# A change to a kernel

A Trainium2 kernel in raw Bass. Each change is traced through the code before it is run; then its result is given, and at the end why.

## The inputs

From the reference program:

~~~python
D_MODEL = 2048
BATCH = 1
SEQ = 256
DEPTH = 1
DEC_BATCH = 8
DEC_SEQ = 16
PAST_LEN = 256
CHUNK = 64
SWA_WIDTH = D_MODEL // 2
GLA_WIDTH = D_MODEL - SWA_WIDTH
SWA_HEAD_DIM = 64
SWA_HEADS = SWA_WIDTH // SWA_HEAD_DIM
SWA_KV_HEADS = max(1, SWA_HEADS // 8)
SWA_GROUP = SWA_HEADS // SWA_KV_HEADS
WINDOW = 128
WINDOW_CHUNKS = WINDOW // CHUNK
BAND = (WINDOW_CHUNKS + 1) * CHUNK
GLA_HEADS = 4
GLA_DV = GLA_WIDTH // GLA_HEADS
GLA_DK = GLA_DV // 2
GLA_GATE_RANK = 16
GLA_GATE_NORM = 16.0
GLA_BLOCK = 16
N_GROUPS = 4
EXPERTS_PER_GROUP = 8
N_EXPERTS = N_GROUPS * EXPERTS_PER_GROUP
TOP_K = 2
EXPERT_HIDDEN = D_MODEL // 4
MOE_BLOCK = 128
N_MOD = 6
EPS = 1e-6
NEG_INF = -1e30
IN_SIZES = (SWA_HEADS * SWA_HEAD_DIM, SWA_KV_HEADS * SWA_HEAD_DIM, SWA_KV_HEADS * SWA_HEAD_DIM,
            GLA_HEADS * GLA_DK, GLA_HEADS * GLA_DK, GLA_HEADS * GLA_DV, GLA_HEADS * GLA_DV,
            GLA_GATE_RANK)
D_IN = sum(IN_SIZES)
~~~

The reference program's inputs, by name, type and shape:

~~~text
x_prompt: float32 [1, 256, 2048]
x_sample: float32 [8, 16, 2048]
cache_swa_k: float32 [1, 8, 128, 2, 64]
cache_swa_v: float32 [1, 8, 128, 2, 64]
state_gla: float32 [1, 8, 4, 128, 256]
c_prompt: float32 [1, 2048]
c_sample: float32 [8, 2048]
g_mix_norm: float32 [1, 2048]
g_ffn_norm: float32 [1, 2048]
w_ada: float32 [1, 2048, 12288]
b_ada: float32 [1, 12288]
w_in: float32 [1, 2048, 4368]
attn_sinks: float32 [1, 16]
w_gla_gate: float32 [1, 16, 512]
b_gla_gate: float32 [1, 512]
g_gla_norm: float32 [1, 256]
w_out: float32 [1, 2048, 2048]
w_router_group: float32 [1, 2048, 4]
b_router_group: float32 [1, 4]
w_router_expert: float32 [1, 2048, 32]
b_router_expert: float32 [1, 32]
w_expert_gate: float32 [1, 32, 2048, 512]
w_expert_up: float32 [1, 32, 2048, 512]
w_expert_down: float32 [1, 32, 512, 2048]
g_final: float32 [2048]
~~~

## The kernel

This version passes the check below. Parts that the changes do not touch are left out, as marked.

~~~python
from contextlib import ExitStack
import concourse.bass as bass
from concourse import mybir
from concourse.alu_op_type import AluOpType as ALU
ACT = mybir.ActivationFunctionType
AX = mybir.AxisListType
F32 = mybir.dt.float32
I32 = mybir.dt.int32
U32 = mybir.dt.uint32
P = 128
D = 2048
KC = D // P
NT = 3
TOK = NT * P
NMOD = 6
DEC_B, DEC_T = 8, 16
WIN, CHUNK, HD = 128, 64, 64
SWA_H, SWA_KV = 16, 2
DK, DV, GH, GB = 128, 256, 4, 16
# ... lines 20 to 23 left out
QN = 512
# ... lines 25 to 27 left out
COL_KV, COL_QB, COL_VB, COL_AB = 1024, 1280, 2304, 4352
PRE = 8
RING = 12
U_ADA0 = 0
U_KVA = 2 * KC
U_T = U_KVA + 3
U_V = U_T + 48
U_ADA4 = U_V + 16
U_OUT = U_ADA4 + 32
# ... lines 37 to 53 left out
        self.eng, self.sem, self.n, self.extra, self.at = eng, sem, 0, 0, 0
# ... lines 55 to 70 left out
def encoder_step(nc, A, O):
    with ExitStack() as ctx:
        def sb(name, shape, dt=F32):
            return ctx.enter_context(nc.sbuf_tensor(name, shape, dt))
        def sem(name):
            return ctx.enter_context(nc.semaphore(name))
        ring = sb("ring", [P, RING * D])
        xbuf = sb("xbuf", [P, NT * D])
        hbuf = sb("hbuf", [P, KC * TOK])
        zbuf = sb("zbuf", [P, 16 * TOK])
        dbuf = sb("dbuf", [P, 2 * D])
        kva = sb("kva", [P, NT, 256])
        modr = sb("modr", [P, NMOD, QN])
        low = sb("low", [P, 1024])
        abT = low[:, 0:TOK]
        wgate = low[:, 512:1024]
        gheadb = sb("gheadb", [P, DV])
        sinkb = sb("sinkb", [P, SWA_H])
        sinks_s = sb("sinks_s", [P, SWA_KV])
        ident = sb("ident", [P, P])
# ... lines 91 to 94 left out
        par_col = sb("par_col", [P, 2])
# ... lines 96 to 98 left out
        stat = sb("stat", [P, 64])
        rs = sb("rs", [P, 3, 4])
# ... lines 101 to 111 left out
        bank = [ctx.enter_context(nc.psum_tensor(f"bank{i}", [P, QN], F32)) for i in range(8)]
# ... lines 113 to 117 left out
        arena = ring[:, PRE * D:RING * D]
        x = xbuf[:, :].rearrange("p (t d) -> p t d", t=NT)
        vr = xbuf[:, :].rearrange("p (a t c) -> p a t c", a=2, t=NT)
        hT = hbuf[:, :].rearrange("p (k n) -> p k n", k=KC)
        zT = zbuf[:, :].rearrange("p (k n) -> p k n", k=16)
        crow = zbuf[0:9, 0:D]
        ctmp = dbuf[:, 2560:2704].rearrange("p (k r) -> p k r", k=KC)
        bias = arena[:, 0:2048].rearrange("p (m c) -> p m c", m=4)
        mix_gain = arena[:, 3072:3584]
        ffn_gain = arena[:, 5120:5632]
        modT = arena[:, 7300:7588].rearrange("p (m k r) -> p m k r", m=2, k=KC)
# ... lines 129 to 135 stand in the diff
        dec = arena[:, 7040:7136].rearrange("p (h b) -> p h b", h=GH)
        past_kT = arena[:, 0:2048].rearrange("p (b j n) -> p b j n", b=DEC_B, j=SWA_KV)
        kT2 = arena[:, 2048:2816].rearrange("p (j n) -> p j n", j=SWA_KV)
        q_s = hbuf[:, 4096:5120].rearrange("p (b j n) -> p b j n", b=DEC_B, j=SWA_KV)
        v_new = arena[0:16, 3072:4096].rearrange("p (b c) -> p b c", b=DEC_B)
        kdup = arena[:, 5120:5888].rearrange("p (t j u c) -> p t j u c", t=NT, j=SWA_KV, u=2)
        cache_v = arena[:, 4096:5120].rearrange("p (b c) -> p b c", b=DEC_B)
# ... lines 143 to 161 stand in the diff
        tab_a = hbuf[:, 5120:5152].bitcast(I32)
        tab_f = hbuf[:, 5152:5248].rearrange("p (q e) -> p q e", q=3)
        gbc = dbuf[:, :].rearrange("p (q c) -> p q c", q=2)
        mul_tmp = zbuf[:, 0:1536].rearrange("p (u c) -> p u c", u=NT)
        h2 = [zbuf[:, 2048:4096], zbuf[:, 4096:6144]]
# ... lines 167 to 180 left out
        unit_used = sem("unit_used")
        x_in, c_in, small_in, cache_in, bias_in = (sem(n) for n in ("x_in", "c_in", "small_in", "cache_in", "bias_in"))
# ... lines 183 to 185 left out
        mods, modT_ps, modT_sb = sem("mods"), sem("modT_ps"), sem("modT_sb")
        h_prompt, h_sample = sem("h_prompt"), sem("h_sample")
        ev_a, ev_v = sem("ev_a"), sem("ev_v")
        kv_out, vnew_in = sem("kv_out"), sem("vnew_in")
# ... lines 190 to 197 stand in the diff
        osq, r_exp, og_sb, ogT_ps, ogT_sb = sem("osq"), sem("r_exp"), sem("og_sb"), sem("ogT_ps"), sem("ogT_sb")
        gbc_ps, gbc_sb = sem("gbc_ps"), sem("gbc_sb")
        x_in2, x1, x1sq, x1sum = sem("x_in2"), sem("x1"), sem("x1sq"), sem("x1sum")
# ... lines 201 to 220 left out
        in_v = w_in.rearrange("(k p) c -> p k c", p=P)
        out_v = w_out.rearrange("(k p) c -> p k c", p=P)
# ... lines 223 to 225 left out
        st_v = A["state_gla"][0].rearrange("b h k v -> b k h v")
        so_v = O["gla_state_sample"][0].rearrange("b h k v -> b k h v")
        yout = [O["y_prompt"][0, 0:P, :], O["y_prompt"][0, P:2 * P, :],
                O["y_sample"].rearrange("b t d -> (b t) d")]
        y_rows = y_dram.rearrange("(k t p g) c -> t p k (g c)", k=2, t=NT, g=2)
        h2_rows = h2_dram.rearrange("(t p g) c -> t p (g c)", t=NT, g=2)
        H2_STEPS = [(q, t, q) for q in range(4) for t in range(2)] + [(4 + q, 2, q) for q in range(4)]
        LOGIT_BANK = (2, 5, 2)
# ... lines 234 to 241 stand in the diff
        @block.sync
        def _(sp):
            sp.dma_start(crow[0:1, :], A["c_prompt"]).then_inc(c_in, 16)
            sp.dma_start(crow[1:9, :], A["c_sample"]).then_inc(c_in, 16)
            for t in range(2):
                sp.dma_start(x[:, t, :], A["x_prompt"][0, t * P:(t + 1) * P, :]).then_inc(x_in, 16)
            sp.dma_start(x[:, 2, :], A["x_sample"].rearrange("b t d -> (b t) d")).then_inc(x_in, 16)
            def fetch(n, src, dst=None, shift=0):
                if n >= PRE:
                    sp.wait_ge(unit_used, n - PRE + 1 + shift)
                dst = unit(n % PRE) if dst is None else dst
                sp.dma_start(dst, src).then_inc(loaded[n % PRE], 16)
            def quad(s):
                return unit(s).rearrange("p (k c) -> p k c", k=4)
# ... lines 256 to 264 left out
            with sp.Fori(0, 2) as a:
                n = U_T
                for b in range(2):
                    for q in range(4):
                        fetch(n, in_v[:, 4 * q:4 * q + 4, bass.ds(a * COL_QB + QN * b, QN)], quad(n % PRE), 24 * a)
                        n += 1
# ... lines 271 to 291 stand in the diff
                        if j < PRE:
                            last = max(n for n in range(U_MOE) if n % PRE == j)
# ... lines 294 to 301 stand in the diff
                    if j < 8:
                        src = (eg_v if j < 4 else eu_v)[:, bass.ds(e, 1), 4 * (j % 4):4 * (j % 4) + 4, :]
                        src = src.rearrange("p e k f -> p (e k) f")
                        dst = quad(j)
                    else:
                        src = ed_v[:, bass.ds(e, 1), j - 8, :].rearrange("p e d -> p (e d)")
                        dst = unit(j)
                    sp.dma_start(dst, src).then_inc(loaded[j], 16)
# ... lines 310 to 330 left out
        def _(pool):
# ... lines 332 to 334 left out
            link(g.affine_select(out=ident[:, :], in_=ident[:, :], compare_op=ALU.not_equal, fill=1.0, base=0,
                                 pattern=[[-1, P]], channel_multiplier=1))
# ... lines 337 to 339 left out
            def blocks(m, strict, value):
                v = m[:, :].rearrange("p (b c) -> p b c", c=GB)
                link(g.memset(m[:, :], value))
                if strict:
                    link(g.affine_select(out=v, in_=v, compare_op=ALU.is_gt, fill=0.0, base=0,
                                         pattern=[[-GB, 8], [-1, GB]], channel_multiplier=1))
                    link(g.affine_select(out=v, in_=v, compare_op=ALU.is_ge, fill=0.0, base=GB - 1,
                                         pattern=[[GB, 8], [0, GB]], channel_multiplier=-1))
                else:
                    link(g.affine_select(out=v, in_=v, compare_op=ALU.is_ge, fill=0.0, base=0,
                                         pattern=[[GB, 8], [1, GB]], channel_multiplier=-1))
# ... lines 351 to 357 stand in the diff
                                 pattern=[[1, P]], channel_multiplier=-1))
            link(g.memset(band[:, :], 0.0))
# ... lines 360 to 362 left out
            for q in range(4):
                s0 = sel[32 * q:32 * q + 32, 0, :]
                s1 = sel[32 * q:32 * q + 32, 1, :].rearrange("p (b c) -> p b c", b=8)
                link(g.affine_select(out=s0, in_=s0, compare_op=ALU.not_equal, fill=1.0, base=0,
                                     pattern=[[0, P]], channel_multiplier=1))
                link(g.affine_select(out=s1, in_=s1, compare_op=ALU.not_equal, fill=1.0, base=-1,
                                     pattern=[[-1, 8], [0, 16]], channel_multiplier=1))
# ... lines 370 to 402 left out
            for u in range(2):
                for h in range(4):
                    r = 64 * u + 16 * h
                    g.dma_start(sinks_s[r:r + 16, :], sk[u, h].broadcast_to([16, SWA_KV]),
                                allow_slow_non_contiguous=True).then_inc(small_in, 16)
            ck = A["cache_swa_k"][0].rearrange("b w j c -> w b j c")
            for u in range(2):
                for j in range(SWA_KV):
# ... lines 411 to 416 stand in the diff
                g.dma_start(O[name + "_prompt"][0, 0].rearrange("w j c -> w (j c)"), kva[:, 1, c:c + 128]).then_inc(kv_out, 16)
                g.dma_start(O[name + "_sample"][0].rearrange("b t j c -> (b t) (j c)"), kva[:, 2, c:c + 128]).then_inc(kv_out, 16)
            pool.wait_ge(kv_out, 64)
            pool.wait_ge(mods, 3)
            g.dma_start(v_new[:, :, :], O["swa_v_sample"][0].rearrange("b t j c -> t b (j c)")).then_inc(vnew_in, 16)
# ... lines 422 to 424 left out
            g.dma_start(br[:, 0:GRP], A["b_router_group"].broadcast_to([P, GRP])).then_inc(router_in, 16)
            g.dma_start(br[:, GRP:], A["b_router_expert"].broadcast_to([P, NE])).then_inc(router_in, 16)
# ... lines 427 to 449 stand in the diff
            g.dma_start(x[:, 2, :], A["x_sample"].rearrange("b t d -> (b t) d")).then_inc(x_in2, 16)
            for t in range(NT):
# ... lines 452 to 528 left out
        def _(pe):
# ... lines 530 to 596 left out
            def block_V(n, extra):
                for q in range(4):
                    landed(n + q, extra)
                    w = unit((n + q) % PRE).rearrange("p (k c) -> p k c", k=4)
                    for kk_ in range(4):
                        k = 4 * q + kk_
                        for t in range(NT):
                            last = mm(bank[t][:, :], hT[:, k, t * P:(t + 1) * P], w[:, kk_, :],
                                      start=(k == 0), stop=(k == KC - 1))
                    last.then_inc(unit_used, 1)
            with pe.Fori(0, 2) as a:
                for b in range(2):
                    pe.wait_ge(ev_a, 2 * a + (1 + b))
                    pe.wait_ge(ev_v, 2 * a + (1 + b))
                    block_T(U_T + 12 * b, 48 * a)
                    if b == 0:
# ... lines 613 to 623 stand in the diff
            pe.wait_ge(ev_a, 9)
            pe.wait_ge(ev_v, 9)
            for j in range(SWA_KV):
                for t in range(NT):
                    last = tr(bank[j][:, t * P:(t + 1) * P], kdup[:, t, j, :, :].rearrange("p u c -> p (u c)"), ident[:, :])
# ... lines 629 to 692 left out
            for s in range(24 + 3):
# ... lines 694 to 697 left out
                for n in range(min(32 * s // 26, 32), min(32 * (s + 1) // 26, 32)):
                    if n == KC:
                        pe.wait_ge(mods, 6)
                    ada(7, U_ADA4 + n, n % KC)
                if 0 <= s - 3 < 24:
                    values(s - 3)
            pe.wait_ge(consts, 1)
# ... lines 705 to 767 stand in the diff
                        if kind:
                            pe.wait_ge(gbc_sb, before + q + 1)
                        r = slice(32 * q, 32 * q + 32)
                        mm(bank[banks[q]][:, :], sel[r, kind, :], modr[r, m, :], start=True, stop=True).then_inc(gbc_ps, 1)
            pe.wait_ge(ogT_sb, 2 * NT)
# ... lines 773 to 897 left out
        def _(act):
# ... lines 899 to 924 left out
            for k in range(KC):
                af(hT[:, k, 0:2 * P], hT[:, k, 0:2 * P], ACT.Identity, scale=modT[:, 1, k, 0:1], bias=modT[:, 0, k, 0:1]).then_inc(h_prompt, 1)
            act.wait_ge(unit_used, U_KVA + 3)
            cp(kva[:, 0, :], bank[0][:, 0:256])
            cp(kva[:, 1, :], bank[1][:, 0:256]).then_inc(ev_a, 1)
            with act.Fori(0, 2) as a:
                for b in range(2):
                    act.wait_ge(unit_used, 24 * a + (U_T + 12 * b + 4))
                    for c in range(2):
# ... lines 934 to 945 stand in the diff
            link(nc.scalar.copy(stat[:, 40:41], stat[:, 0:1]))
            for s in range(24 + 3):
# ... lines 948 to 955 left out
                if 0 <= s - 2 < 24:
# ... lines 957 to 966 left out
                    else:
                        cp(dst[:, 0:256], src[:, 0:256])
                        cp(dst[0:16, 256:512], src[0:16, 256:512]).then_inc(pT_sb, 1)
                if 0 <= s - 3 < 24:
                    r = s - 3
                    act.wait_ge(o_ps, r + 1)
                    src = bank[6][:, 0:P]
                    if r < 16:
                        cp(hT[:, r % 8, (r // 8) * P:(r // 8 + 1) * P], src).then_inc(o_sb, 1)
                    else:
# ... lines 977 to 1010 stand in the diff
                act.wait_ge(gbc_ps, n + 1)
                cp(gbc[:, n // 4, (n % 4) * QN:(n % 4 + 1) * QN], bank[GATE_BANKS[0][n % 4]][:, :]).then_inc(gbc_sb, 1)
            for b in range(4):
                act.wait_ge(x1, b + 2)
                for t in range(NT):
# ... lines 1016 to 1018 left out
                    af(sq_tmp[:, QN * (n % 8):QN * (n % 8) + QN], x[:, t, QN * b:QN * b + QN], ACT.Square,
                       accum_out=x1_parts[:, t, b:b + 1]).then_inc(x1sq, 1)
# ... lines 1021 to 1083 left out
        def _(dve):
# ... lines 1085 to 1131 left out
            last.then_inc(ev_v, 1)
            with dve.Fori(0, 2) as a:
                for b in range(2):
                    dve.wait_ge(unit_used, 24 * a + (U_T + 12 * b + 4))
                    for c in range(2, 4):
                        last = cp(zT[:, bass.ds(8 * a + (4 * b + c), 1), :].rearrange("p a n -> p (a n)"), bank[c][:, 0:TOK])
                    last.then_inc(ev_v, 1)
                dve.wait_ge(unit_used, 24 * a + (U_T + 24))
                m = bass.ds(a + 2, 1)
# ... lines 1141 to 1150 stand in the diff
            last.then_inc(kdup_sb, 1)
            dve.wait_ge(unit_used, U_ADA4)
            for j in range(SWA_KV):
                for b in range(DEC_B):
# ... lines 1155 to 1196 left out
            def late_mod(m):
                dve.wait_ge(unit_used, U_ADA4 + KC * (m - 3))
                tt(modr[:, m, :], bank[7][:, :], modr[:, m, :], ALU.add).then_inc(mods, 1)
            for s in range(25):
                if s == 13:
                    late_mod(4)
                if s < 24:
                    soft_a(s)
                if s:
# ... lines 1206 to 1279 stand in the diff
            dve.wait_ge(gbc_sb, 8)
            dve.wait_ge(x_in2, 48)
            dve.nop().then_inc(x1, 1)
            with dve.Fori(0, 2) as a:
                link.enter(a, 6)
                for b in range(2):
                    dve.wait_ge(unit_used, 8 * a + (U_OUT + 4 * b + 4))
# ... lines 1287 to 1466 left out
~~~

## The check

Each version is built for the chip and then run in the instruction-level simulator with its race detector on. The run must end, and the outputs must be finite and agree with the reference within bounds. A version can fail by a data race, a semaphore race, a deadlock, NaN or inf, wrong values, a read of memory that it has not written, or a refusal by the build. The simulator fills memory that was never written with NaN and refuses most reads of bytes that still belong to an earlier tile.

## Change 1, to the kernel above

~~~diff
--- before.py
+++ after.py
@@ -129,7 +129,7 @@
         cT = dbuf[:, 2048:2560].rearrange("p (k r) -> p k r", k=KC)
         empty = arena[:, 7200:7297].bitcast(I32)
         tri_le = arena[:, 6144:6272]
-        tri_les = arena[:, 6272:6400]
+        after = arena[:, 6272:6400]
         tri_gts = arena[:, 6400:6528]
         band = arena[:, 6528:6784]
         par_row = arena[:, 6784:7040].rearrange("p (u n) -> p u n", u=2)
@@ -143,19 +143,23 @@
         cache_k2 = dbuf[:, 0:2048].rearrange("p (b j u c) -> p b j u c", b=DEC_B, j=SWA_KV, u=2)
         sS = [dbuf[:, 0:512], dbuf[:, 2560:3072], arena[:, 7680:8192]]
         PT = dbuf[:, 3072:4096].rearrange("p (u n) -> p u n", u=2)
-        lg = arena[:, 0:512]
-        ebT = arena[:, 512:1024]
-        enbT = arena[:, 1024:1536]
-        esuf = arena[:, 1536:2048]
-        kk = arena[:, 2048:3072].rearrange("p (u n) -> p u n", u=2)
-        qdm = arena[:, 3072:4096].rearrange("p (u h n) -> p u h n", u=2, h=GH)
-        AT = arena[:, 4096:4608]
-        Sp = [zbuf[:, 1024 * u:1024 * u + 1024] for u in range(2)]
-        og = dbuf[:, 0:1024]
+        lg = arena[:, 0:1536].rearrange("p (t c) -> p t c", t=NT)
+        E = arena[:, 1536:3584].rearrange("p (h l n) -> p h l n", h=GH, l=4)
+        kd = arena[:, 3584:4096].rearrange("p (h n) -> p h n", h=GH)
+        esuf = arena[:, 4096:4608]
+        kk = arena[:, 4608:5120]
+        AT = arena[:, 5632:6144]
         ogsq = arena[:, 7680:8192]
-        Sin = [dbuf[:, 1024:2048], dbuf[:, 2048:3072]]
-        Sout = [dbuf[:, 3072:4096], Sp[0]]
-        silu_r = zbuf[:, 2048:3072]
+        ebT = arena[:, 1536:2048]
+        qdm = arena[:, 2048:3072].rearrange("p (u h n) -> p u h n", u=2, h=GH)
+        kks = [arena[:, 3072:3584], kk]
+        levels = modr[:, 0, :]
+        until, causal = modr[:, 1, 0:128], modr[:, 1, 128:256]
+        state = zbuf[:, 0:1024]
+        pre = zbuf[:, 1024:1536].rearrange("p (h n) -> p h n", h=GH)
+        Sin = [dbuf[:, :].rearrange("p (q c) -> p q c", q=4),
+               ring[:, D:3 * D].rearrange("p (q c) -> p q c", q=4)]
+        r_tmp = [arena[:, 1024 * u:1024 * u + 1024] for u in range(2)]
         kflat = kva[:, :, :].rearrange("p t c -> p (t c)")
         wr = kflat[:, 0:576].rearrange("p (k c) -> p k c", k=KC)
         br = kflat[:, 576:612]
@@ -190,8 +194,10 @@
         kdup_sb, kT_ps, kT_sb = sem("kdup_sb"), sem("kT_ps"), sem("kT_sb")
         sc_ps, sc_sb, nm_sb, p_exp, p_sb = sem("sc_ps"), sem("sc_sb"), sem("nm_sb"), sem("p_exp"), sem("p_sb")
         pT_ps, pT_sb, o_ps, o_sb = sem("pT_ps"), sem("pT_sb"), sem("o_ps"), sem("o_sb")
-        lg_ps, lg_abs, lg_ln, lg_sb = sem("lg_ps"), sem("lg_abs"), sem("lg_ln"), sem("lg_sb")
+        lg_ps, lg_ln, lg_sb = sem("lg_ps"), sem("lg_ln"), sem("lg_sb")
         cum_ps, cum_exp, qk_sb, a_ps, a_sb = sem("cum_ps"), sem("cum_exp"), sem("qk_sb"), sem("a_ps"), sem("a_sb")
+        suf_ps, suf_exp, kk_sb, go_ps, gla_consts = sem("suf_ps"), sem("suf_exp"), sem("kk_sb"), sem("go_ps"), sem("gla_consts")
+        silu_sb = sem("silu_sb")
         s_in = [sem("s_in0"), sem("s_in1")]
         s_st = [sem("s_st0"), sem("s_st1")]
         kv_ps, s_new, inter, sp_out = sem("kv_ps"), sem("s_new"), sem("inter"), sem("sp_out")
@@ -234,8 +240,12 @@
         GATE_BANKS = ((3, 4, 6, 7), (0, 1, 6, 7))
         def steps_done(n):
             return 2 * n if n <= 4 else 4 + n
-        def kv_bank(i, h):
-            return (2, 0)[i % 2] + h // 2
+        GO_BANKS = (5, 6, 7, 1)
+        OUTER_BANKS = (0, 2, 3, 4)
+        def o_bank(t, h):
+            if t == 2:
+                return bank[GO_BANKS[h]][:, 0:DV]
+            return bank[5 + h // 2][:, (h % 2) * DV:(h % 2 + 1) * DV]
         def loads_before(s):
             return len(range(s, U_MOE, PRE)) if s < PRE else 0
         block = ctx.enter_context(nc.Block())
@@ -271,21 +281,20 @@
                     for k in range(8 * b, 8 * b + 8):
                         fetch(n, ada_v[:, k, bass.ds(a + 2, 1), :].rearrange("p m c -> p (m c)"), None, 24 * a)
                         n += 1
-            with sp.Fori(0, 2) as a:
-                for b in range(2):
-                    for q in range(4):
-                        n = U_V + 4 * b + q
-                        fetch(n, in_v[:, 4 * q:4 * q + 4, bass.ds(a * (2 * QN) + (COL_VB + QN * b), QN)],
-                              quad(n % PRE), 8 * a)
+            for i in range(4):
+                for q in range(4):
+                    n = U_V + 4 * i + q
+                    c = COL_VB + QN * ((i + 2) % 4)
+                    fetch(n, in_v[:, 4 * q:4 * q + 4, c:c + QN], quad(n % PRE))
             for m in range(2):
                 for k in range(KC):
                     fetch(U_ADA4 + m * KC + k, ada_v[:, k, 4 + m, :])
-            with sp.Fori(0, 2) as a:
-                for b in range(2):
-                    for q in range(4):
-                        n = U_OUT + 4 * b + q
-                        fetch(n, out_v[:, 4 * q:4 * q + 4, bass.ds(a * (2 * QN) + QN * b, QN)],
-                              quad(n % PRE), 8 * a)
+            for i in range(4):
+                for q in range(4):
+                    n = U_OUT + 4 * i + q
+                    if n == U_OUT + 6:
+                        sp.wait_ge(s_st[1], 64)
+                    fetch(n, out_v[:, 4 * q:4 * q + 4, QN * i:QN * i + QN], quad(n % PRE))
             def expert(e, first):
                 for j in range(UE):
                     if first:
@@ -294,8 +303,7 @@
                             sp.wait_ge(unit_used, last + 1)
                         elif j == PRE:
                             sp.wait_ge(og_sb, NT)
-                            sp.wait_ge(inter, 24)
-                            sp.wait_ge(s_new, 24)
+                            sp.wait_ge(s_new, 6)
                             sp.wait_ge(mods, NMOD + 2)
                     else:
                         sp.wait_ge(unit_used, U_MOE + UE * (e - 1) + j + 1)
@@ -351,7 +359,6 @@
                     link(g.affine_select(out=v, in_=v, compare_op=ALU.is_ge, fill=0.0, base=0,
                                          pattern=[[-GB, 8], [0, GB]], channel_multiplier=1))
             blocks(tri_le, False, 1.0)
-            blocks(tri_les, False, 1.0 / 16.0)
             blocks(tri_gts, True, 1.0 / 16.0)
             link(g.memset(tri_lt[:, :], 1.0))
             link(g.affine_select(out=tri_lt[:, :], in_=tri_lt[:, :], compare_op=ALU.is_gt, fill=0.0, base=0,
@@ -411,6 +418,29 @@
                     g.dma_start(cache_k2[:, :, j, u, :], ck[:, :, j, :]).then_inc(cache_in, 16)
             g.dma_start(cache_v[:, :, :], A["cache_swa_v"][0].rearrange("b w j c -> w b (j c)")).then_inc(cache_in, 16)
             g.dma_start(slots_dram.rearrange("(p c) a -> p (c a)", p=P), empty[:, :]).then_inc(slots_init, 16)
+            def pairs(m, w):
+                v = m.rearrange("p (b u c) -> p b u c", u=2, c=w)
+                n, left, right = P // (2 * w), v[:, :, 0, :], v[:, :, 1, :]
+                link(g.memset(m, 1.0 / 16.0))
+                link(g.affine_select(out=left, in_=left, compare_op=ALU.is_gt, fill=0.0, base=0,
+                                     pattern=[[-2 * w, n], [-1, w]], channel_multiplier=1))
+                link(g.affine_select(out=left, in_=left, compare_op=ALU.is_ge, fill=0.0, base=w - 1,
+                                     pattern=[[2 * w, n], [0, w]], channel_multiplier=-1))
+                link(g.affine_select(out=right, in_=right, compare_op=ALU.is_ge, fill=0.0, base=w,
+                                     pattern=[[2 * w, n], [1, w]], channel_multiplier=-1))
+                link(g.affine_select(out=right, in_=right, compare_op=ALU.is_ge, fill=0.0, base=-w,
+                                     pattern=[[-2 * w, n], [0, w]], channel_multiplier=1))
+            pool.wait_ge(modT_ps, 2)
+            blocks(levels[:, 0:P], False, 1.0 / 16.0)
+            for l, w in enumerate((16, 32, 64)):
+                pairs(levels[:, (l + 1) * P:(l + 2) * P], w)
+            for m, value in ((until, 1.0 / 16.0), (causal, 1.0)):
+                link(g.memset(m, value))
+                link(g.affine_select(out=m, in_=m, compare_op=ALU.is_ge, fill=0.0, base=0,
+                                     pattern=[[1, P]], channel_multiplier=-1))
+            link(g.memset(after, 1.0 / 16.0))
+            g.affine_select(out=after, in_=after, compare_op=ALU.is_gt, fill=0.0, base=0,
+                            pattern=[[-1, P]], channel_multiplier=1).then_inc(gla_consts, 1)
             pool.wait_ge(ev_a, 1)
             pool.wait_ge(ev_v, 1)
             for name, c in (("swa_k", 0), ("swa_v", 128)):
@@ -427,23 +457,16 @@
             for q in range(4):
                 g.dma_start(ffn_gain[32 * q:32 * q + 32].unsqueeze(1), gf[q:q + 1].broadcast_to([32, 1, QN])).then_inc(router_in, 16)
             pool.wait_ge(mods, 7)
-            for b in range(DEC_B):
-                u = b % 2
-                if b >= 2:
-                    pool.wait_ge(inter, 16 + b - 1)
-                    pool.wait_ge(s_new, 16 + b - 1)
-                g.dma_start(Sin[u].rearrange("p (h v) -> p h v", h=GH), st_v[b]).then_inc(s_in[u], 16)
-                if b == 1:
-                    pool.wait_ge(s_new, 16)
-                    g.dma_start(O["gla_state_prompt"][0, 0].rearrange("h k v -> k h v"),
-                                Sp[0].rearrange("p (h v) -> p h v", h=GH)).then_inc(sp_out, 16)
-                if b >= 1:
-                    pool.wait_ge(s_new, 16 + b)
-                    g.dma_start(so_v[b - 1], Sout[(b - 1) % 2].rearrange("p (h v) -> p h v", h=GH)).then_inc(s_st[(b - 1) % 2], 16)
-            pool.wait_ge(s_new, 24)
-            g.dma_start(so_v[7], Sout[1].rearrange("p (h v) -> p h v", h=GH)).then_inc(s_st[1], 16)
-            pool.wait_ge(s_st[0], 64)
-            pool.wait_ge(s_st[1], 64)
+            for u in range(2):
+                for q in range(4):
+                    g.dma_start(Sin[u][:, q, :].rearrange("p (h v) -> p h v", h=GH), st_v[2 * q + u]).then_inc(s_in[u], 16)
+            pool.wait_ge(s_new, 2)
+            g.dma_start(O["gla_state_prompt"][0, 0].rearrange("h k v -> k h v"),
+                        state.rearrange("p (h v) -> p h v", h=GH)).then_inc(sp_out, 16)
+            for u in range(2):
+                pool.wait_ge(s_new, 2 * u + 4)
+                for q in range(4):
+                    g.dma_start(so_v[2 * q + u], Sin[u][:, q, :].rearrange("p (h v) -> p h v", h=GH)).then_inc(s_st[u], 16)
             pool.wait_ge(og_sb, NT)
             for t in range(2):
                 g.dma_start(x[:, t, :], A["x_prompt"][0, t * P:(t + 1) * P, :]).then_inc(x_in2, 16)
@@ -613,11 +636,10 @@
                         pe.wait_ge(mods, a + 3)
                     for k in range(8 * b, 8 * b + 8):
                         ada(4, U_T + 4 + 4 * b + k, k, 48 * a)
-            with pe.Fori(0, 2) as a:
-                for b in range(2):
-                    pe.wait_ge(ev_a, 2 * a + (5 + b))
-                    pe.wait_ge(ev_v, 2 * a + (5 + b))
-                    block_V(U_V + 4 * b, 16 * a)
+            for i in range(4):
+                pe.wait_ge(ev_a, 5 + i)
+                pe.wait_ge(ev_v, 5 + i)
+                block_V(U_V + 4 * i, 0)
             pe.wait_ge(kdup_sb, 1)
             pe.wait_ge(cache_in, 80)
             pe.wait_ge(mods, 5)
@@ -705,63 +727,115 @@
             pe.wait_ge(small_in, 16 * 15)
             pe.wait_ge(o_sb, 24)
             def gate_logits(t):
-                mm(bank[2][:, :], abT[:, t * P:(t + 1) * P], wgate, start=True, stop=True).then_inc(lg_ps, 1)
-            def cumulated(t):
+                mm(bank[5 + t][:, :], abT[:, t * P:(t + 1) * P], wgate, start=True, stop=True).then_inc(lg_ps, 1)
+            def decays(t):
                 pe.wait_ge(lg_sb, t + 1)
+                if t == 2:
+                    pe.wait_ge(cum_exp, 8)
+                    for h in range(GH):
+                        last = mm(bank[0][:, h * P:(h + 1) * P], lg[:, t, h * P:(h + 1) * P], levels[:, 0:P], start=True, stop=True)
+                    last.then_inc(cum_ps, 1)
+                    return
+                for h in range(GH):
+                    n = GH * t + h
+                    if n >= 2:
+                        pe.wait_ge(cum_exp, n - 1)
+                    mm(bank[n % 2][:, :], lg[:, t, h * P:(h + 1) * P], levels, start=True, stop=True).then_inc(cum_ps, 1)
+            def suffixes(t):
                 if t:
-                    pe.wait_ge(s_new, 8 * t)
-                for h in range(GH):
-                    mm(bank[1][:, h * P:(h + 1) * P], lg[:, h * P:(h + 1) * P], tri_les[:, :], start=True, stop=True)
-                mm(bank[2][:, :], tri_gts[:, :], lg, start=True, stop=True)
+                    pe.wait_ge(s_new, t)
+                mm(bank[2][:, :], (tri_gts if t == 2 else after)[:, :], lg[:, t, :], start=True, stop=True)
+                if t == 1:
+                    for h in range(GH):
+                        mm(bank[7][:, h * P:(h + 1) * P], lg[:, t, h * P:(h + 1) * P], until, start=True, stop=True)
                 for h in range(GH):
                     last = tr(bank[3][:, h * P:(h + 1) * P], zT[:, 12 + h, t * P:(t + 1) * P], ident[:, :])
-                last.then_inc(cum_ps, 1)
-            gate_logits(0)
-            cumulated(0)
-            for t in range(NT):
-                cols = slice(t * P, (t + 1) * P)
+                last.then_inc(suf_ps, 1)
+            def within(t):
                 pe.wait_ge(qk_sb, t + 1)
+                if t:
+                    pe.wait_ge(a_sb, t)
                 for h in range(GH):
-                    last = mm(bank[0][:, h * P:(h + 1) * P], zT[:, 12 + h, cols], zT[:, 8 + h, cols], start=True, stop=True)
+                    c = h * P
+                    if t == 2:
+                        last = mm(bank[4][:, c:c + P], zT[:, 12 + h, t * P:(t + 1) * P], zT[:, 8 + h, t * P:(t + 1) * P],
+                                  start=True, stop=True)
+                        continue
+                    mm(bank[4][:, c:c + P], kd[:, h, :], E[:, h, 0, :], start=True, stop=True)
+                    for l, w in ((1, 16), (2, 32), (3, 64)):
+                        for r in range(0, P, 2 * w):
+                            last = mm(bank[4][r:r + w, c + r + w:c + r + 2 * w], E[:, h, l, r:r + w], E[:, h, l, r + w:r + 2 * w],
+                                      start=True, stop=True)
                 last.then_inc(a_ps, 1)
+            def outputs(t):
                 pe.wait_ge(a_sb, t + 1)
                 if t:
                     pe.wait_ge(ogT_sb, 2 * t)
                 for h in range(GH):
-                    mm(bank[4 + h][:, 0:DV], AT[:, h * P:(h + 1) * P], vr[:, 0, t, h * DV:(h + 1) * DV],
-                       start=True, stop=False, skip_group_check=True)
-                def outer(i):
-                    q = slice(32 * (i // 2), 32 * (i // 2) + 32)
-                    for h in range(GH):
-                        last = mm(bank[kv_bank(i, h)][:, (h % 2) * DV:(h % 2 + 1) * DV], kk[q, i % 2, h * P:(h + 1) * P],
-                                  vr[q, 0, t, h * DV:(h + 1) * DV], start=True, stop=True)
-                    last.then_inc(kv_ps, 1)
-                outer(0)
-                for i in range(8):
-                    B = 8 * t + i
-                    q = slice(32 * (i // 2), 32 * (i // 2) + 32)
-                    u = i % 2
-                    if B:
-                        pe.wait_ge(s_new, B)
-                    if i < 7:
-                        outer(i + 1)
-                    if t < 2:
-                        S = Sp[B % 2]
-                    else:
-                        pe.wait_ge(s_in[u], 16 * (i // 2 + 1))
-                        S = Sin[u]
-                    for h in range(GH):
-                        last = mm(bank[4 + h][q, 0:DV], qdm[:, u, h, q], S[:, h * DV:(h + 1) * DV],
+                    last = mm(o_bank(t, h), AT[:, h * P:(h + 1) * P], vr[:, 0, t, h * DV:(h + 1) * DV],
+                              start=True, stop=(t == 0), skip_group_check=True)
+                    if t == 1:
+                        last = mm(o_bank(t, h), pre[:, h, :], state[:, h * DV:(h + 1) * DV], start=False, stop=True)
+                if t < 2:
+                    last.then_inc(go_ps, 1)
+            def states(t):
+                pe.wait_ge(kk_sb, t + 1)
+                for h in range(GH):
+                    last = mm(bank[2 + h // 2][:, (h % 2) * DV:(h % 2 + 1) * DV], kk[:, h * P:(h + 1) * P],
+                              vr[:, 0, t, h * DV:(h + 1) * DV], start=True, stop=True)
+                last.then_inc(kv_ps, 1)
+            def from_states(u):
+                pe.wait_ge(s_in[u], 64)
+                for h in range(GH):
+                    for q in range(4):
+                        r = slice(32 * q, 32 * q + 32)
+                        last = mm(bank[GO_BANKS[h]][r, 0:DV], qdm[:, u, h, r], Sin[u][:, q, h * DV:(h + 1) * DV],
                                   start=False, stop=(u == 1), skip_group_check=True)
-                    last.then_inc(inter, 1)
-                if t + 1 < NT:
-                    gate_logits(t + 1)
-                    cumulated(t + 1)
+                if u == 1:
+                    last.then_inc(go_ps, 1)
+            def outer(n):
+                if n == 0:
+                    pe.wait_ge(kk_sb, 3)
+                else:
+                    pe.wait_ge(s_new, 2 + n)
+                for hh in range(2):
+                    h = 2 * (n % 2) + hh
+                    for q in range(4):
+                        r = slice(32 * q, 32 * q + 32)
+                        last = mm(bank[OUTER_BANKS[q]][:, hh * DV:(hh + 1) * DV], kks[n // 2][r, h * P:(h + 1) * P],
+                                  vr[r, 0, 2, h * DV:(h + 1) * DV], start=True, stop=True)
+                last.then_inc(kv_ps, 1)
+            def mixed_T(t):
                 pe.wait_ge(og_sb, t + 1)
                 for c in range(8):
-                    last = tr(bank[4 + c // 4][:, (c % 4) * P:(c % 4 + 1) * P], og[:, c * P:(c + 1) * P], ident[:, :])
+                    last = tr(bank[5 + c // 4][:, (c % 4) * P:(c % 4 + 1) * P], vr[:, 0, t % 2, c * P:(c + 1) * P], ident[:, :])
                     if c % 4 == 3:
                         last.then_inc(ogT_ps, 1)
+            for t in range(NT):
+                gate_logits(t)
+            pe.wait_ge(gla_consts, 1)
+            decays(0)
+            suffixes(0)
+            within(0)
+            decays(1)
+            outputs(0)
+            states(0)
+            suffixes(1)
+            within(1)
+            mixed_T(0)
+            outputs(1)
+            states(1)
+            decays(2)
+            suffixes(2)
+            within(2)
+            mixed_T(1)
+            outputs(2)
+            from_states(0)
+            from_states(1)
+            outer(0)
+            mixed_T(2)
+            for n in range(1, 4):
+                outer(n)
             def spread(m, banks, before):
                 for kind in range(2):
                     for q in range(4):
@@ -934,12 +1008,23 @@
                         last = cp(zT[:, bass.ds(8 * a + (4 * b + c), 1), :].rearrange("p a n -> p (a n)"), bank[c][:, 0:TOK])
                     last.then_inc(ev_a, 1)
             vflat = xbuf[:, :].rearrange("p (a c) -> p a c", a=2)
-            with act.Fori(0, 2) as a:
-                for b in range(2):
-                    act.wait_ge(unit_used, 8 * a + (U_V + 4 * b + 4))
-                    for c in range(2):
-                        last = cp(vflat[:, bass.ds(a, 1), 1024 * c + QN * b:1024 * c + QN * b + QN].rearrange("p a n -> p (a n)"), bank[c][:, :])
-                    last.then_inc(ev_a, 1)
+            def sigmoid_exp(t):
+                if t == 2:
+                    act.wait_ge(silu_sb, 1)
+                af(r_tmp[t % 2], vr[:, 1, t, :], ACT.Exp, scale=-1.0).then_inc(r_exp, 1)
+            for i in range(4):
+                act.wait_ge(unit_used, U_V + 4 * i + 4)
+                for c in range(2):
+                    o = 1024 * c + QN * (i % 2)
+                    last = cp(vflat[:, 1 - i // 2, o:o + QN], bank[c][:, :])
+                last.then_inc(ev_a, 1)
+                if i == 1:
+                    act.wait_ge(mods, 5)
+                    act.wait_ge(ev_a, 7)
+                    act.wait_ge(ev_v, 7)
+                    for t in range(NT):
+                        sigmoid_exp(t)
+            act.wait_ge(silu_sb, NT)
             act.wait_ge(kT_ps, 1)
             for q in range(4):
                 last = cp(past_kT[:, 2 * q:2 * q + 2, :, :].rearrange("p b j n -> p (b j n)"), bank[2 + q][:, :])
@@ -977,34 +1062,56 @@
                         b = r - 16
                         cp(hT[:, 0:8, 256 + 16 * b:272 + 16 * b], src.rearrange("p (c n) -> p c n", c=8)).then_inc(o_sb, 1)
             def log1p_exp(t):
-                act.wait_ge(lg_abs, t + 1)
-                link(af(lg, lg, ACT.Exp, scale=-1.0))
-                af(lg, lg, ACT.Ln, bias=1.0).then_inc(lg_ln, 1)
-            def cum_exps(t):
-                act.wait_ge(cum_ps, t + 1)
-                af(ebT, bank[1][:, :], ACT.Exp)
-                af(enbT, bank[1][:, :], ACT.Exp, scale=-1.0)
-                af(esuf, bank[2][:, :], ACT.Exp).then_inc(cum_exp, 1)
+                act.wait_ge(lg_ps, t + 1)
+                link(af(lg[:, t, :], bank[5 + t][:, :], ACT.Abs))
+                link(af(lg[:, t, :], lg[:, t, :], ACT.Exp, scale=-1.0))
+                af(lg[:, t, :], lg[:, t, :], ACT.Ln, bias=1.0).then_inc(lg_ln, 1)
+            def decay_exps(t):
                 if t:
-                    act.wait_ge(og_sb, t)
-                af(silu_r, vr[:, 1, t, :], ACT.Exp, scale=-1.0).then_inc(r_exp, 1)
-            log1p_exp(0)
-            cum_exps(0)
-            for t in range(NT):
-                act.wait_ge(inter, 8 * t + 8)
+                    act.wait_ge(a_ps, t)
+                if t == 2:
+                    act.wait_ge(cum_ps, 9)
+                    af(ebT, bank[0][:, :], ACT.Exp)
+                    af(kd, bank[0][:, :].rearrange("p (h n) -> p h n", h=GH), ACT.Exp, scale=-1.0).then_inc(cum_exp, 1)
+                    return
                 for h in range(GH):
-                    last = af(ogsq[:, (h % 2) * DV:(h % 2 + 1) * DV], bank[4 + h][:, 0:DV], ACT.Square, accum_out=stat[:, 48 + h:49 + h])
+                    n = GH * t + h
+                    act.wait_ge(cum_ps, n + 1)
+                    af(E[:, h, :, :].rearrange("p l n -> p (l n)"), bank[n % 2][:, :], ACT.Exp)
+                    af(kd[:, h, :], bank[n % 2][:, 0:P], ACT.Exp, scale=-1.0).then_inc(cum_exp, 1)
+            def suffix_exps(t):
+                act.wait_ge(suf_ps, t + 1)
+                if t == 1:
+                    af(pre.rearrange("p h n -> p (h n)"), bank[7][:, :], ACT.Exp)
+                if t:
+                    act.wait_ge(kk_sb, t)
+                af(esuf, bank[2][:, :], ACT.Exp).then_inc(suf_exp, 1)
+            def head_norms(t):
+                act.wait_ge(go_ps, t + 1)
+                for h in range(GH):
+                    last = af(ogsq[:, (h % 2) * DV:(h % 2 + 1) * DV], o_bank(t, h), ACT.Square, accum_out=stat[:, 48 + h:49 + h])
                     if h % 2 and h < 3:
                         link(last)
                 last.then_inc(osq, 1)
-                if t + 1 < NT:
-                    log1p_exp(t + 1)
                 inv_rms(osq, t + 1, slice(48, 52), slice(0, 4), DV)
-                if t + 1 < NT:
-                    cum_exps(t + 1)
+            def mixed_copy(t):
                 for q in range(2):
                     act.wait_ge(ogT_ps, 2 * t + q + 1)
-                    cp(hT[:, 8 + 4 * q:12 + 4 * q, t * P:(t + 1) * P], bank[4 + q][:, :].rearrange("p (k c) -> p k c", k=4)).then_inc(ogT_sb, 1)
+                    cp(hT[:, 8 + 4 * q:12 + 4 * q, t * P:(t + 1) * P], bank[5 + q][:, :].rearrange("p (k c) -> p k c", k=4)).then_inc(ogT_sb, 1)
+            for t in range(NT):
+                log1p_exp(t)
+            decay_exps(0)
+            suffix_exps(0)
+            decay_exps(1)
+            head_norms(0)
+            suffix_exps(1)
+            mixed_copy(0)
+            head_norms(1)
+            decay_exps(2)
+            suffix_exps(2)
+            mixed_copy(1)
+            head_norms(2)
+            mixed_copy(2)
             act.wait_ge(s_st[0], 64)
             act.wait_ge(s_st[1], 64)
             for n in range(8):
@@ -1141,10 +1248,26 @@
                 tt(modr[:, m, :].rearrange("p m c -> p (m c)"), bank[4][:, :],
                    bias[:, m, :].rearrange("p m c -> p (m c)"), ALU.add).then_inc(mods, 1)
             vflat = xbuf[:, :].rearrange("p (a c) -> p a c", a=2)
-            with dve.Fori(0, 2) as a:
-                for b in range(2):
-                    dve.wait_ge(unit_used, 8 * a + (U_V + 4 * b + 4))
-                    cp(vflat[:, bass.ds(a, 1), 2048 + QN * b:2048 + QN * b + QN].rearrange("p a n -> p (a n)"), bank[2][:, :]).then_inc(ev_v, 1)
+            def silu_gain(t):
+                dve.wait_ge(r_exp, t + 1)
+                s_ = r_tmp[t % 2]
+                link(ts(s_, s_, 1.0, None, ALU.add))
+                link(v.reciprocal(s_, s_))
+                link(tt(vr[:, 1, t, :], vr[:, 1, t, :], s_, ALU.mult))
+                r4 = vr[:, 1, t, :].rearrange("p (h n) -> p h n", h=GH)
+                tt(r4, r4, gheadb[:, :].unsqueeze(1).broadcast_to([P, GH, DV]), ALU.mult).then_inc(silu_sb, 1)
+            for i in range(4):
+                dve.wait_ge(unit_used, U_V + 4 * i + 4)
+                o = 2048 + QN * (i % 2)
+                cp(vflat[:, 1 - i // 2, o:o + QN], bank[2][:, :]).then_inc(ev_v, 1)
+                if i == 0:
+                    dve.wait_ge(ev_a, 5)
+                    dve.wait_ge(ev_v, 5)
+                    link(ts(zT[:, 8:12, :], zT[:, 8:12, :], DK ** -0.5, None, ALU.mult))
+                if i == 1:
+                    dve.wait_ge(small_in, 16 * 15)
+                    for t in range(NT):
+                        silu_gain(t)
             dve.wait_ge(ev_a, 1)
             for u in range(2):
                 last = cp(kdup[:, :, :, u, :], kva[:, :, 0:128].rearrange("p t (j c) -> p t j c", j=SWA_KV))
@@ -1206,74 +1329,101 @@
                     soft_b(s - 1)
             late_mod(5)
             dve.wait_ge(o_sb, 24)
-            link(v.memset(Sp[0], 0.0))
-            def gate_abs(t):
-                dve.wait_ge(lg_ps, t + 1)
-                link(cp(AT, bank[2][:, :]))
-                stt(lg, AT, -1.0, AT, ALU.mult, ALU.max).then_inc(lg_abs, 1)
             def log_sigmoid(t):
                 dve.wait_ge(lg_ln, t + 1)
-                stt(lg, AT, 0.0, lg, ALU.min, ALU.subtract).then_inc(lg_sb, 1)
-            gate_abs(0)
-            log_sigmoid(0)
-            for t in range(NT):
-                cols = slice(t * P, (t + 1) * P)
-                dve.wait_ge(cum_exp, t + 1)
-                for u in range(2):
-                    stt(kk[:, u, :], bank[3][:, :], par_col[:, u:u + 1], esuf, ALU.mult, ALU.mult)
-                q3 = zT[:, 8:12, cols]
-                k3 = zT[:, 12:16, cols]
-                e3 = ebT.rearrange("p (h n) -> p h n", h=GH)
-                tt(k3, k3, enbT.rearrange("p (h n) -> p h n", h=GH), ALU.mult)
-                link(stt(q3, q3, DK ** -0.5, e3, ALU.mult, ALU.mult))
-                for u in range(2):
-                    tt(qdm[:, u, :, :], q3, par_row[:, u:u + 1, :].broadcast_to([P, GH, P]), ALU.mult)
-                cp(dec[:, :, 8 * t:8 * t + 8], ebT.rearrange("p (h b n) -> p h b n", h=GH, b=8)[:, :, :, 15]).then_inc(qk_sb, 1)
+                stt(lg[:, t, :], bank[5 + t][:, :], 0.0, lg[:, t, :], ALU.min, ALU.subtract).then_inc(lg_sb, 1)
+            def decayed(t):
+                q3, k3 = zT[:, 8:12, t * P:(t + 1) * P], zT[:, 12:16, t * P:(t + 1) * P]
+                if t == 2:
+                    dve.wait_ge(suf_ps, 3)
+                    dve.wait_ge(cum_exp, 9)
+                    e3 = ebT.rearrange("p (h n) -> p h n", h=GH)
+                    link(tt(q3, q3, e3, ALU.mult))
+                    tt(k3, k3, kd, ALU.mult)
+                    for u in range(2):
+                        tt(qdm[:, u, :, :], q3, par_row[:, u:u + 1, :].broadcast_to([P, GH, P]), ALU.mult)
+                    cp(dec[:, :, 16:24], ebT.rearrange("p (h b n) -> p h b n", h=GH, b=8)[:, :, :, 15]).then_inc(qk_sb, 1)
+                    return
+                dve.wait_ge(cum_exp, GH * t + GH)
+                tt(kd, kd, k3, ALU.mult)
+                for l, w in ((1, 16), (2, 32), (3, 64)):
+                    el = E[:, :, l, :].rearrange("p h (b u c) -> p h b u c", u=2, c=w)
+                    for u, src in ((0, k3), (1, q3)):
+                        e, a = el[:, :, :, u, :], src.rearrange("p h (b u c) -> p h b u c", u=2, c=w)[:, :, :, u, :]
+                        if w == 64:
+                            e, a = e[:, :, 0, :], a[:, :, 0, :]
+                        tt(e, a, e, ALU.mult)
+                tt(E[:, :, 0, :], q3, E[:, :, 0, :], ALU.mult).then_inc(qk_sb, 1)
+            def keys(t):
+                dve.wait_ge(suf_exp, t + 1)
+                if t == 1:
+                    link(cp(dec[:, :, 0], pre[:, :, P - 1]))
+                    tt(pre, zT[:, 8:12, t * P:(t + 1) * P], pre, ALU.mult)
+                if t == 2:
+                    for u in range(2):
+                        last = stt(kks[u], bank[3][:, :], par_col[:, u:u + 1], esuf, ALU.mult, ALU.mult)
+                else:
+                    last = tt(kk, bank[3][:, :], esuf, ALU.mult)
+                last.then_inc(kk_sb, 1)
+            def masked(t):
                 dve.wait_ge(a_ps, t + 1)
-                tt(AT.rearrange("p (h n) -> p h n", h=GH), bank[0][:, :].rearrange("p (h n) -> p h n", h=GH),
-                   tri_le[:, :].unsqueeze(1).broadcast_to([P, GH, P]), ALU.mult).then_inc(a_sb, 1)
-                for i in range(8):
-                    B = 8 * t + i
-                    dve.wait_ge(kv_ps, B + 1)
-                    if t < 2:
-                        S, new = Sp[B % 2], Sp[1 - B % 2]
-                        if B:
-                            dve.wait_ge(inter, B)
-                            dve.wait_ge(s_new, B)
-                    else:
-                        S, new = Sin[i % 2], Sout[i % 2]
-                        dve.wait_ge(s_in[i % 2], 16 * (i // 2 + 1))
-                        if i >= 2:
-                            dve.wait_ge(s_st[i % 2], 16 * (i // 2))
-                        elif i == 1:
-                            dve.wait_ge(sp_out, 16)
+                if t:
+                    dve.wait_ge(go_ps, t)
+                tt(AT.rearrange("p (h n) -> p h n", h=GH), bank[4][:, :].rearrange("p (h n) -> p h n", h=GH),
+                   (tri_le if t == 2 else causal)[:, :].unsqueeze(1).broadcast_to([P, GH, P]), ALU.mult).then_inc(a_sb, 1)
+            def new_state(t):
+                dve.wait_ge(kv_ps, t + 1)
+                if t == 0:
+                    for q in range(2):
+                        last = cp(state[:, 2 * DV * q:2 * DV * (q + 1)], bank[2 + q][:, :])
+                else:
                     for h in range(GH):
                         c = slice(h * DV, (h + 1) * DV)
-                        last = stt(new[:, c], S[:, c], dec[:, h, B:B + 1], bank[kv_bank(i, h)][:, (h % 2) * DV:(h % 2 + 1) * DV],
+                        last = stt(state[:, c], state[:, c], dec[:, h, 0:1], bank[2 + h // 2][:, (h % 2) * DV:(h % 2 + 1) * DV],
                                    ALU.mult, ALU.add)
-                    last.then_inc(s_new, 1)
-                    if i == 0:
-                        dve.wait_ge(r_exp, t + 1)
-                        link(ts(silu_r, silu_r, 1.0, None, ALU.add))
-                    elif i < 5:
-                        c = slice((i - 1) * DV, i * DV)
-                        link(v.reciprocal(silu_r[:, c], silu_r[:, c]))
-                    elif i == 5:
-                        link(tt(silu_r, silu_r, vr[:, 1, t, :], ALU.mult))
-                    elif i == 6:
-                        r4 = silu_r.rearrange("p (h n) -> p h n", h=GH)
-                        link(tt(r4, r4, gheadb[:, :].unsqueeze(1).broadcast_to([P, GH, DV]), ALU.mult))
-                if t + 1 < NT:
-                    gate_abs(t + 1)
-                    log_sigmoid(t + 1)
+                last.then_inc(s_new, 1)
+            def sample_states(n):
+                dve.wait_ge(kv_ps, 3 + n)
+                u = n // 2
+                for hh in range(2):
+                    h = 2 * (n % 2) + hh
+                    c = slice(h * DV, (h + 1) * DV)
+                    for q in range(4):
+                        S = Sin[u][:, q, c]
+                        last = stt(S, S, dec[:, h, 16 + 2 * q + u:17 + 2 * q + u], bank[OUTER_BANKS[q]][:, hh * DV:(hh + 1) * DV],
+                                   ALU.mult, ALU.add)
+                last.then_inc(s_new, 1)
+            def gated_norm(t):
                 dve.wait_ge(osq, t + 1)
                 refine(t + 2, slice(48, 52), slice(0, 4), DV)
-                if t:
-                    dve.wait_ge(ogT_ps, 2 * t)
+                dve.wait_ge(kv_ps, min(t, 1) + 1)
+                if t == 2:
+                    dve.wait_ge(ogT_ps, 2)
                 for h in range(GH):
                     c = slice(h * DV, (h + 1) * DV)
-                    last = stt(og[:, c], bank[4 + h][:, 0:DV], rs[:, 0, h:h + 1], silu_r[:, c], ALU.mult, ALU.mult)
+                    last = stt(vr[:, 0, t % 2, c], o_bank(t, h), rs[:, 0, h:h + 1], vr[:, 1, t, c], ALU.mult, ALU.mult)
                 last.then_inc(og_sb, 1)
+            for t in range(NT):
+                log_sigmoid(t)
+            decayed(0)
+            keys(0)
+            masked(0)
+            new_state(0)
+            decayed(1)
+            keys(1)
+            gated_norm(0)
+            masked(1)
+            new_state(1)
+            gated_norm(1)
+            decayed(2)
+            keys(2)
+            masked(2)
+            dve.wait_ge(s_in[0], 64)
+            sample_states(0)
+            gated_norm(2)
+            dve.wait_ge(s_in[1], 64)
+            for n in range(1, 4):
+                sample_states(n)
             dve.wait_ge(router_in, 128)
             dve.wait_ge(mods, NMOD + 1)
             stt(modr[:, 4, :], modr[:, 4, :], 1.0, ffn_gain, ALU.add, ALU.mult).then_inc(mods, 1)
~~~

### Trace

1. Hunks in order.
   - Buffers: `tri_les` becomes `after`. The arena is re-cut (`lg` 0:1536, `E` 1536:3584, `kd`, `esuf`, `kk`, `AT`). `levels`, `until` and `causal` go in `modr` rows 0 and 1. `state` and `pre` go in zbuf. `Sin` becomes all of dbuf plus `ring[:, D:3*D]`. `r_tmp` is arena 0:2048.
   - Semaphores: `lg_abs` goes; `suf_ps`, `suf_exp`, `kk_sb`, `go_ps`, `gla_consts`, `silu_sb` come.
   - Helpers: `kv_bank` becomes `GO_BANKS`, `OUTER_BANKS`, `o_bank`.
   - sp: the V and OUT loops are unrolled, with the R columns first; a wait on `s_st[1]` at `U_OUT + 6`; the expert guard uses `s_new` 6.
   - pool: the masks are built; all eight sample states load at once, and stores are in place.
   - PE, ACT, DVE: the GLA is rewritten with 128-token levels; the silu gain moves into the V phase.

2. Masks. `pairs` keeps, in left columns, p > n up to the left end, and in right columns, the right start up to p <= n. So `E` left times `E` right is the decay from key to query. Blocks w=16 (r=0,32,64,96), w=32 (r=0,64) and w=64 (r=0) cover every 16-block pair above the diagonal, and `causal` zeroes below. Output partitions start at 0, 32, 64 or 96, which are legal column tiles. Each is `start=True` and overwrites. The arithmetic holds.

3. Are `modr` rows 0 and 1 free when pool writes them? `pool.wait_ge(modT_ps, 2)` follows their transposes by its count; the increments are left out. PE waits `gla_consts` before `decays(0)`, and the earlier builders are linked. No fault is visible here.

4. `r_tmp` against bias (arena 0:2048): `act.wait_ge(mods, 5)` follows the rows 2 and 3 adds. Against `past_kT`: `act.wait_ge(silu_sb, NT)` precedes the copy that fills it. For t=2, `silu_sb` 1 frees slot 0. These waits close it.

5. Ring slots. U_KVA=32, U_T=35, U_V=83, U_ADA4=99, U_OUT=131. `Sin[1]` is slots 1 and 2. Their last users are units 129 and 130, that is the last two ada units, and `mods` 7 follows `unit_used` 131. The next users are 137 and 138; `n == U_OUT + 6` is 137 and waits `s_st[1]` 64. Slots 1 and 2 are guarded at both ends.

6. PSUM bank 7. Before, `gate_logits` wrote bank 2 only. Now `mm(bank[5 + t][:, :], ...)` with t=2 writes bank 7. Who used it last? `ada(7, U_ADA4 + n, n % KC)` accumulates module 5 there for n=16..31. DVE reads it in `late_mod(5)`: `tt(modr[:, m, :], bank[7][:, :], ...)`, which increments `mods` to 7.

7. Does PE wait for that read? The PE lines before `gate_logits(0)` are `consts` 1, `small_in` 240 and `o_sb` 24. The wait `mods` 6 at n=16 covers module 4 only. On DVE the order is `soft_b(23)` at s=24, then `late_mod(5)`, then `dve.wait_ge(o_sb, 24)`. The chain to `o_sb` 24 runs through the probabilities of step 23, their transposes, `pT_sb`, values(23) and ACT's copy. The DVE work it needs ends at `soft_b(23)`, one instruction too early.

8. Could the final ada order it? n=30,31 issue at s=25 (800//26=30, 832//26=32), which lets `late_mod(5)` start. PE at s=26 runs values(23), then the gate logits, and none of these waits on `mods` 7. In the old code the first writes of bank 7 came after `a_sb`, a DVE increment later than `late_mod(5)`; that ordering went with the move. `gla_consts` is waited after the three logits and comes from pool before `mods` 7. So a PE write and a DVE read of bank 7 are unordered on the printed lines. The Trainium skill's PSUM page says two engines on one bank and quadrant are not arbitrated and must be guarded by a semaphore. The DVE read may often finish first in time, but that is no order.

9. dbuf. `Sin[0]` is `dbuf[:, :]`, 4096 columns, so q=3 is 3072:4096, which is `PT`. Pool issues it after `pool.wait_ge(mods, 7)`. ACT's `cp(dst...)` for step 23, apparently into `PT`, and PE's values(23) are not before `mods` 7, which follows only `soft_b(23)` and the ada units. The old loads touched dbuf 1024:3072; the old `Sout[0]` at 3072 was written by DVE after `o_sb` 24. So on the printed lines the DMA write into `PT` looks unordered with the last value matmul. Pool lines 422 to 424 are left out, and so are the definitions of values; this second place is slightly less certain.

10. GLA waits. DVE order is keys(1), gated_norm(0), masked(1). PE order is decays(1), outputs(0), states(0), suffixes(1), within(1), mixed_T(0). ACT's head_norms(0) needs `go_ps` 1 from outputs(0), after `a_sb` 1. suffixes(1) waits `s_new` 1, from new_state(0), after `kv_ps` 1. mixed_T(0) waits `og_sb` 1, reached by DVE without it. No cycle appears.

11. Reuse for t=2. ACT waits `a_ps` 2 before `ebT` and `kd`; DVE waits `cum_exp` 9 before `qdm`; `kks[0]` (3072:3584) replaces E head 3, whose readers finished by `a_ps` 2. Counts close: `cum_exp` 4+4+1=9, `s_new` 2+4=6, `kv_ps` 2+4=6, `go_ps` 3. The outer banks 0, 2, 3, 4 are consumed by `kk_sb` 3 and `a_sb` 3; later rounds wait `s_new` 3 to 5.

12. `vr` reuse: gated_norm(t) overwrites `vr[:, 0, t % 2]` after `kv_ps` 1 or 2, and for t=2 after `ogT_ps` 2, when mixed_T(0) has read it. Outer products read `vr[:, 0, 2]`, untouched.

13. Weighing. The arithmetic, counts and deadlock checks hold. Two accesses lack an order: the gate logits into bank 7 against `late_mod(5)`, and the `Sin[0]` load over `PT`. The timing may hide both from the values, but a race detector working on ordering should report one of them first. The forecast is a data race.

Verdict before the run: it fails with a data race (chance of passing: 21 in 100).

### Result

The version failed with a data race.

~~~text
PsumBankConflict: PSUM bank conflict (core 0): PE WRITE(bank7) and the earlier DVE READ(bank7) both use PSUM bank 7, partitions 0-31, and nothing orders them: the earlier instruction is DVE instruction #322 and engine PE is only synchronized with DVE instructions through #321.
Prior Instruction I-5037 : DVE TensorTensor wait:S[unit_used]>=131 out=[dt.float32@modr_set+2560:[[3072, 128], [1, 512]]] in=[dt.float32@bank7_set:[[512, 128], [1, 512]], dt.float32@modr_set+2560:[[3072, 128], [1, 512]]] op=AluOpType.add  update:S[mods]++1
Current Instruction I-2505 :  PE Matmult out=[dt.float32@bank7_set:[[512, 128], [1, 512]]] in=[dt.float32@low_set+512:[[1024, 128], [1, 512]], dt.float32@low_set+256:[[1024, 128], [1, 128]]] start_tensor_calc=True stop_tensor_calc=True tile_size=(128, 128) tile_position=(0, 0)  update:S[lg_ps]++1
~~~

## Trying a fix

Steps 6 to 8 found it: I-2505 is `gate_logits(2)`, I-5037 is `late_mod(5)`, DVE #322; PE knows only #321. PE needs `mods` 7. Same slip: later PE work lacks `s_new` 6; `o_sb` 24 on pool (step 9) and `sp_out` for the reuse of `state` are added as a precaution.

~~~diff
--- before.py
+++ after.py
@@ -458,4 +458,5 @@
                 g.dma_start(ffn_gain[32 * q:32 * q + 32].unsqueeze(1), gf[q:q + 1].broadcast_to([32, 1, QN])).then_inc(router_in, 16)
             pool.wait_ge(mods, 7)
+            pool.wait_ge(o_sb, 24)
             for u in range(2):
                 for q in range(4):
@@ -812,4 +813,5 @@
                     if c % 4 == 3:
                         last.then_inc(ogT_ps, 1)
+            pe.wait_ge(mods, 7)
             for t in range(NT):
                 gate_logits(t)
@@ -837,4 +839,5 @@
             for n in range(1, 4):
                 outer(n)
+            pe.wait_ge(s_new, 6)
             def spread(m, banks, before):
                 for kind in range(2):
@@ -1113,4 +1116,5 @@
             head_norms(2)
             mixed_copy(2)
+            act.wait_ge(sp_out, 16)
             act.wait_ge(s_st[0], 64)
             act.wait_ge(s_st[1], 64)
~~~

`mods` 7 follows the DVE read of bank 7, and needs from PE only work that it has already issued, so no cycle arises. `o_sb` 24 puts the `Sin[0]` loads after the last use of `PT`. `s_new` 6 ends the reads of the outer banks before PE writes them again, and `sp_out` 16 ends the read of `state`. All four counts are reached without the waiting instructions. The remaining risk is a fault in left-out lines that the first one hid. Chance of passing: 77 in 100.

The patched version stopped with an error in the simulator.

~~~text
RuntimeError: I-2629: start=False matmul into bank5 outside an open accumulation group in that PSUM bank (none started, already stopped, or the data belongs to another group): missing start=True?
~~~

### A second try, on top of the first

The first try's fault is gone: the run passes the gate logits in bank 7 and shows a second fault that the race hid. I-2629 lies 124 numbers after I-2505, the old `gate_logits(2)`. Counting PE instructions and waits from there leads to `outputs(1)`, head 0, whose `o_bank(1, 0)` is in bank 5. The change opens that group with `start=True, stop=False, skip_group_check=True`, then adds `pre` times `state` with `start=False` and no such flag. The flagged opener likely records no open group, so the checked second matmul finds none. The old pairs carried the flag throughout. With `start` and `stop` unchanged, a repair must give both members one treatment. Both cover all partitions and the same columns, so an ordinary checked group suffices; t=2, whose members cover single quadrants, keeps the flag. This keeps more checking, not less.

~~~diff
--- before.py
+++ after.py
@@ -775,5 +775,5 @@
                 for h in range(GH):
                     last = mm(o_bank(t, h), AT[:, h * P:(h + 1) * P], vr[:, 0, t, h * DV:(h + 1) * DV],
-                              start=True, stop=(t == 0), skip_group_check=True)
+                              start=True, stop=(t == 0), skip_group_check=(t == 2))
                     if t == 1:
                         last = mm(o_bank(t, h), pre[:, h, :], state[:, h * DV:(h + 1) * DV], start=False, stop=True)
~~~

For t=1 each head now opens, adds and closes a checked group before the next head starts in the same bank, the form `block_V` uses. For t=0 each matmul opens and closes alone, as in `states`. For t=2 all members keep the flag, as in the old code, with each quadrant stopped at u=1. No wait or count changes. The reading of the flag is inferred, and later left-out lines may still hide a fault. Chance of passing: 77 in 100.

The patched version passed the check.

The run confirms that `mods` 7 and the paired flag suffice together with three more waits; it was not run on a chip. `mods` 7 cures the race; the flag edit leaves the matmuls unchanged and checks more. `o_sb` 24, `s_new` 6 and `sp_out` 16 rest on left-out lines and are unproven alone. Try 2's "members cover single quadrants" is false of the t = 2 opener, which covers all partitions.

## Why change 1 failed

The earlier kernel wrote its logits to bank 2. Its first GLA write to bank 7 stood behind `pe.wait_ge(a_sb, t + 1)`, a DVE increment later than `late_mod(5)`, so the order came for free and left with the move.

The deciding rule is in the first message, and the Trainium skill's PSUM page agrees: two engines on one bank and quadrant need a semaphore. Per that page an overlap on a chip raises `PSUM_COLLISION`, and the colliding reader mostly gets wrong data. Whether the two would overlap in time was not run.

The second fault is one of the simulator's accumulation groups: a matmul with `start=False` that is checked needs an opener that is checked too. With the opener's flag made `(t == 2)` and its `start` and `stop` unchanged, the error went. The order of the two matmuls in each head was already right.

The trace in hindsight. The forecast was right. Steps 6 to 8 decided it: bank 7 for t = 2, its read in `late_mod(5)`, and an `o_sb` chain that ends one DVE instruction early.

Step 13 overstates: "Two accesses lack an order". Only bank 7 is shown. No run reported step 9's `Sin[0]` load over `PT`: the first stopped at bank 7, and the patched version carries a wait for it. Step 9 rested on pool lines 422 to 424 and the body of `values`, both left out. Step 3 also leaned on left-out increments.

Two places were missed. No step looked at `skip_group_check` in `outputs(1)`, where the opener has it and the second matmul does not; the second run stopped there. Steps 11 and 13 passed over `GATE_BANKS[0]`, which names banks 3 and 4. `sample_states(3)` reads them after `gated_norm(2)`, while the printed PE wait `ogT_sb` 6 reaches DVE only through `gated_norm(2)`. The call of `spread` is left out, so this is not certain; the patched version waits for `s_new` 6, and no run tests that line alone.

Recounted and right: units 129, 130, 137 and 138 in slots 1 and 2; `cum_exp` 9; `s_new` 6; `kv_ps` 6; `go_ps` 3; n = 30, 31 at s = 25.

To carry over. When a change moves a matmul's output to another PSUM bank, find the bank's last access by another engine and check that a semaphore raised by that access or by something ordered after it, not by an instruction just before it, is waited for ahead of the new write. Then check that every matmul with `start=False` that does not skip the group check has an opener that does not skip it either.
